# A change to a kernel

A Trainium2 kernel in raw Bass. Each change is traced through the code before it is run; then its result is given, and at the end why.

## The inputs

From the reference program:

~~~python
D_MODEL = 1024
BATCH = 1
SEQ = 1024
DEPTH = 2
N_META = 16
GRID_W = 64
N_MIXERS = 3
RMS_EPS = 1e-6
NA_HEADS = 16
NA_HEAD_DIM = D_MODEL // NA_HEADS
WIN_H = 8
WIN_W = 16
COL_QBLOCK = WIN_W
COL_KBLOCK = 2 * WIN_W
GQA_Q_HEADS = 16
GQA_KV_HEADS = 4
GQA_HEAD_DIM = D_MODEL // GQA_Q_HEADS
Q_BLOCK = 128
ROPE_THETA = 10000.0
ML_HEADS = 4
ML_QK_DIM = D_MODEL // (2 * ML_HEADS)
ML_V_DIM = D_MODEL // ML_HEADS
ML_CHUNK = 64
FFN_RAW = -(-8 * D_MODEL // 3)
FFN_HIDDEN = -(-FFN_RAW // 256) * 256
kernel_name = 'hybrid_natten_gqa_mlstm_encoder'
_drawn_inputs = setup_inputs
def setup_inputs(seed: int = 0) -> dict:
    key = jax.random.key(seed)
    ks = jax.random.split(key, 24)
    f32 = jnp.float32
    n_a = len(range(0, DEPTH, N_MIXERS))
    n_b = len(range(1, DEPTH, N_MIXERS))
    n_c = len(range(2, DEPTH, N_MIXERS))
    def w(k, shape, fan_in):
        return jax.random.normal(k, shape, f32) * (fan_in ** -0.5)
    def gain(k, shape):
        return 1.0 + 0.05 * jax.random.normal(k, shape, f32)
    gqa_cols = (GQA_Q_HEADS + 2 * GQA_KV_HEADS) * GQA_HEAD_DIM
    ml_cols = 2 * ML_HEADS * ML_QK_DIM + 2 * ML_HEADS * ML_V_DIM + 4 * ML_HEADS
    ib = 0.1 * jax.random.normal(ks[15], (n_c, 2, ML_HEADS), f32)
    fb = jnp.linspace(3.0, 6.0, ML_HEADS, dtype=f32) + 0.1 * jax.random.normal(ks[16], (n_c, 2, ML_HEADS), f32)
    c_gate_bias = jnp.stack([ib[:, 0], fb[:, 0], ib[:, 1], fb[:, 1]], axis=1)
    return {
        'x': jax.random.normal(ks[0], (BATCH, SEQ, D_MODEL), f32),
        'meta_tokens': jax.random.normal(ks[1], (N_META, D_MODEL), f32),
        'norm_mix': gain(ks[2], (DEPTH, D_MODEL)),
        'norm_ffn': gain(ks[3], (DEPTH, D_MODEL)),
        'norm_final': gain(ks[4], (D_MODEL,)),
        'a_w_qkv': w(ks[5], (n_a, D_MODEL, 3 * D_MODEL), D_MODEL),
        'a_rel_bias': 0.5 * jax.random.normal(ks[6], (n_a, NA_HEADS, 2 * WIN_H - 1, 2 * WIN_W - 1), f32),
        'a_meta_bias': 0.1 * jax.random.normal(ks[7], (n_a, NA_HEADS, N_META), f32),
        'a_w_o': w(ks[8], (n_a, D_MODEL, D_MODEL), D_MODEL),
        'b_w_qkv': w(ks[9], (n_b, D_MODEL, gqa_cols), D_MODEL),
        'b_q_norm': gain(ks[10], (n_b, GQA_HEAD_DIM)),
        'b_k_norm': gain(ks[11], (n_b, GQA_HEAD_DIM)),
        'b_w_o': w(ks[12], (n_b, D_MODEL, D_MODEL), D_MODEL),
        'c_w_in': w(ks[13], (n_c, D_MODEL, ml_cols), D_MODEL),
        'c_gate_bias': c_gate_bias,
        'c_out_norm': gain(ks[14], (n_c, ML_HEADS * ML_V_DIM)),
        'c_w_o': w(ks[17], (n_c, ML_HEADS * ML_V_DIM, D_MODEL), ML_HEADS * ML_V_DIM),
        'ffn_w1': w(ks[18], (DEPTH, D_MODEL, FFN_HIDDEN), D_MODEL),
        'ffn_w3': w(ks[19], (DEPTH, D_MODEL, FFN_HIDDEN), D_MODEL),
        'ffn_w2': w(ks[20], (DEPTH, FFN_HIDDEN, D_MODEL), FFN_HIDDEN),
    }
def setup_inputs(seed=0):
    import zlib
    import numpy as np
    out = dict(_drawn_inputs(seed))
    spreads = {}
    factors = {'norm_mix': 3.271, 'a_meta_bias': 8.0, 'b_q_norm': 8.0, 'b_k_norm': 8.0}
    for name, (base, spread) in spreads.items():
        noise = np.random.default_rng([zlib.crc32(name.encode()), seed]).standard_normal(out[name].shape)
        drawn = base * np.exp(spread * noise) if base else spread * noise
        out[name] = __import__('jax').numpy.asarray(drawn.astype(out[name].dtype))
    for name, factor in factors.items():
        out[name] = (out[name] * factor).astype(out[name].dtype)
    return out
~~~

## The kernel

This version passes the check below. Parts that the changes do not touch are left out, as marked.

~~~python
from contextlib import ExitStack
import numpy as np
import concourse.bass as bass
from concourse import mybir
from concourse.alu_op_type import AluOpType as ALU
F32 = mybir.dt.float32
F32R = mybir.dt.float32r
BF16 = mybir.dt.bfloat16
ACT = mybir.ActivationFunctionType
AX = mybir.AxisListType
P = 128
D = 1024
# ... lines 13 to 17 left out
CW = 348
TP = NB * CW
BANKS = [(NB, CW), (2, 512)]
# ... lines 21 to 34 left out
HD = 64
# ... lines 36 to 48 left out
NG = 4
GH = NH // NG
QB = 512
NBP = GH * GRID // (2 * QB)
KT = 9
STEPS = NBP * KT
MT = GH * GRID // P
# ... lines 56 to 62 stand in the diff
H_AT = [3, 5, 7, 10, 12, 14, 16, 19, 21, 23]
L_AT = [6, 13, 16, 22, 24]
RCP_AT = [1, 3]
# ... lines 66 to 91 left out
def build(nc, A, C, out):
    es = ExitStack()
    with es:
        def sem(name):
            return es.enter_context(nc.semaphore(name))
        def sb(name, shape, dt, stack=None):
            return (stack or es).enter_context(nc.sbuf_tensor(name, shape, dt))
# ... lines 99 to 104 left out
        PS = es.enter_context(nc.psum_tensor("PS", [P, 8, 512], F32))
        D0, D1 = 0, 3
        STAT_AT = [D1, D1, 5, D1]
        OB = (5, 3)
        wraw = sb("wraw", [P, 2, 512], F32)
        wh = sb("wh", [P, 2, 512], F32R)
# ... lines 111 to 116 stand in the diff
        gnb = sb("gnb", [P, 2], F32)
        ssx = sb("ssx", [P, 9], F32)
        ssv = sb("ssv", [P, 9], F32)
        ssy = sb("ssy", [P, 9], F32)
        sst = sb("sst", [P, 9], F32)
        with ExitStack() as st:
            sb("odd_operands", [P, QW + 2 * TW], F32R, st)
            vg = [sb("vg0", [P, KT, HD], F32, st), sb("vg1", [P, KT, HD], F32, st)]
            rcp = sb("rcp", [P, QB], F32, st)
            sb("uh_rest", [P, KC * TP - QW - 2 * TW - 2 * KT * HD - QB], F32, st)
            sb("odd_queries", [P, QW], F32R, st)
# ... lines 128 to 135 stand in the diff
            c22_ = sb("ffn0_block22", [P, 4, CW], F32, st)
            sb("uh_end", [P, 2 * TP - 4 * CW], F32, st)
            c11 = sb("ffn0_block11", [P, 4, CW], F32, st)
            sb("ul_middle", [P, 6 * TP - 4 * CW], F32, st)
            c21 = sb("ffn0_block21", [P, 4, CW], F32, st)
        uh = sb("uh", [P, KC, TP], F32R)
        ul = sb("ul", [P, KC, TP], F32R)
        with ExitStack() as st_h:
            h = sb("h", [P, KC, TP], F32, st_h)
            with ExitStack() as st:
# ... lines 146 to 148 left out
            with ExitStack() as st:
                with ExitStack() as st2:
                    sqf1 = sb("sqf1", [P, 2, GRID], F32, st2)
                at1 = sb("at1", [P, 2, GRID], F32, st)
                with ExitStack() as st2:
                    fin = sb("fin", [P, OUTS, D], F32, st2)
                with ExitStack() as st2:
# ... lines 156 to 163 left out
                with ExitStack() as st2:
# ... lines 165 to 169 left out
            with ExitStack() as st:
# ... lines 171 to 173 left out
                with ExitStack() as st2:
                    u30 = sb("u30", [P, CW], F32, st2)
                    c220 = sb("c220", [P, CW], F32, st2)
# ... lines 177 to 189 left out
            s1s = [ssq[:, 0:CW], ssq[:, 0:512]]
            u2s = [ssq[:, CW:2 * CW], ssq[:, 512:1024]]
# ... lines 192 to 196 left out
            def sum_part(l, t, i):
                if l:
                    return t[:, i, :, :]
                return t[:, 2:6, :].rearrange("p k t -> p (k t)")[:, 4 * CW * i:4 * CW * i + 4 * CW].rearrange(
                    "p (k c) -> p k c", c=CW)
# ... lines 202 to 212 left out
        with ExitStack() as st:
# ... lines 214 to 231 left out
        with ExitStack() as st:
            with ExitStack() as st2:
# ... lines 234 to 237 left out
            with ExitStack() as st2:
                pf = sb("pf", [P, PB, 2, QB], F32, st2)
# ... lines 240 to 242 left out
            with ExitStack() as st2:
                oh = sb("oh", [P, KC, GRID], F32R, st2)
            qc = sb("qc", [P, 2 * NG, GRID], F32, st)
            with ExitStack() as st2:
# ... lines 247 to 249 left out
            with ExitStack() as st2:
                sqw = sb("sqw", [P, 2, GRID], F32, st2)
            kvc = sb("kvc", [P, NG, TP], F32, st)
            y_gq = sb("y_gq", [P, QB], F32, st)
            epsx = sb("epsx", [P, QB], F32, st)
# ... lines 255 to 257 left out
            v_gq, r_gq = ssq[:, 0:QB], ssq[:, QB:2 * QB]
# ... lines 259 to 261 left out
            qx = [qx0[:, :], ulf[:, 0:QW]]
# ... lines 263 to 268 left out
        def raw(i):
            g, c = divmod(i, 3)
            return kvc[:, g, :] if c == 2 else qc[:, 2 * g + c, :]
# ... lines 272 to 285 left out
        s_un = sem("unit_multiplied")
# ... lines 287 to 328 left out
        U_NA, U_WO, U_FF, U_GQ = 0, [48, 300], [64, 316], 276
        G_NA, G_GQ = 1, 45
        G_WO, G_FF = [25, G_GQ], [34, G_GQ + 9]
        G_ST = [0, 33, G_GQ - 1, G_FF[1] - 1, G_FF[1] + 10]
        U_S = [U_FF[0] + 8, U_FF[1] + 8]
        U_L = [U_S[0] + OPS[0] * ITS, U_S[1] + OPS[1] * ITS]
        MADE = [0, U_GQ - U_S[0]]
# ... lines 336 to 341 left out
        w_kv = w_qkv_b[:, :, NH * HD:].rearrange("p k (s c) -> p k s c", s=2)
# ... lines 343 to 368 left out
        s_ol = sem("o_lo_part_made")
        s_osp0 = sem("o_parts_spilled")
        s_gc = sem("gqa_consts_loaded")
# ... lines 372 to 378 stand in the diff
        s_rl = [sem("turned_chunk_even_loaded"), sem("turned_chunk_odd_loaded")]
        s_ga = sem("head_squares_summed")
        s_va = sem("head_squares_taken")
        s_cn = sem("head_rstd_step")
        s_ro = sem("rope_parts_made")
        s_ra = sem("rope_added")
        s_vf = sem("v_scaled")
        s_sp = sem("head_rstd_spread")
        s_mt = sem("chunk_scaled")
# ... lines 388 to 390 left out
        s_vgh = sem("gqa_v_by_key")
        s_gqh = sem("gqa_hi_made")
        s_gql = sem("gqa_lo_made")
        s_mx = sem("max_scores_done")
        s_mr = sem("max_taken")
        s_mrow = sem("max_row_spread")
        s_mset = sem("max_row_set")
# ... lines 398 to 403 left out
        s_gs1 = sem("gqa_hi_parts")
# ... lines 405 to 433 left out
        def _(sp):
            def fetch(n, slot, src):
                if not (isinstance(n, int) and n < 2):
                    sp.wait_ge(s_wrd, n - 1)
                if len(src.shape) == 4:
                    dst = wraw[:, slot, :].rearrange("p (k s c) -> p k s c", s=2, c=HD)
# ... lines 440 to 512 left out
            sp.dma_start(ident[:, :], C["ident"]).then_inc(s_id, 16)
# ... lines 514 to 524 left out
            sp.dma_start(shifted[:, 0:NH * ARR * EW].rearrange("c (h n) -> h c n", h=NH),
                         bias_table.rearrange("h (b n) -> h b n", b=1).to_broadcast([NH, CB, ARR * EW])
                         ).then_inc(s_brow, 16)
            sp.dma_start(shifted[:, NH * ARR * EW:NH * ARR * EW + 1], ident[0:CB, P - 1:P],
# ... lines 529 to 554 left out
            def fetch_item(i):
                g, c = divmod(i, 3)
                if c < 2:
                    fetch_chunk(U_GQ + 2 * i, w_qkv_b, 2 * P * g + P * c)
# ... lines 559 to 561 left out
            def turn(i):
                sp.wait_ge(s_qraw, i + 1)
                if i >= 2:
                    sp.wait_ge(s_ra, i - 1)
# ... lines 566 to 604 left out
        def _(po):
            def split(n, slot, loads, w=512):
# ... lines 607 to 609 left out
                nc.gpsimd.tensor_tensor(wh[:, slot, 0:w], wraw[:, slot, 0:w],
                                        ones[:, 0:1].to_broadcast([P, w]), ALU.mult).then_inc(s_whi, 1)
# ... lines 612 to 744 left out
            def zero_odd():
# ... lines 746 to 748 left out
                for a in range(0, QW, GRID):
                    nc.gpsimd.tensor_copy(qx[1][64:P, a:a + GRID], zero[64:P, :]).then_inc(s_z1, 1)
# ... lines 751 to 761 left out
            po.wait_ge(s_un, U_GQ + 2 * ITEMS)
# ... lines 763 to 786 left out
            def lo_part(g, part):
                par = g % 2
                po.wait_ge(s_gqh, 5 * g + (part + 1))
                if part == 0:
                    nc.gpsimd.tensor_tensor(ks[par][64:128, 0:TP], kvc[0:64, g, :],
                                            ks[par][0:64, 0:TP].bitcast(F32), ALU.subtract).then_inc(s_gql, 1)
# ... lines 793 to 796 left out
                nc.gpsimd.tensor_tensor(qx[par][0:64, GRID * hh:GRID * hh + GRID], qc[r, 2 * g + c, :],
                                        qh[par][r, GRID * hh:GRID * hh + GRID].bitcast(F32),
                                        ALU.subtract).then_inc(s_gql, 1)
            for g in range(NG):
                for s in range(STEPS):
# ... lines 802 to 809 left out
                    if s in L_AT and g + 1 < NG:
                        po.wait_ge(s_pacc, PADD * n + min(kt, PADD))
                        lo_part(g + 1, L_AT.index(s))
                        po.wait_ge(s_gql, 5 * (g + 1) + L_AT.index(s) + 1)
# ... lines 814 to 816 left out
        def _(pe):
# ... lines 818 to 840 left out
            def dense_of_new_u(n, k, need, l=0, set_=D0):
                if need:
                    pe.wait_ge(s_df, need)
                xh, xl = chunks(u_hi[k]), chunks(u_lo[k])
                unit(n, 0, set_, xh, xl, range(0, 4), True, False, l, KC * k)
                if k != 2:
                    stat(k)
                unit(n + 1, 1, set_, xh, xl, range(4, 8), False, True, l, KC * k)
                if k == 2:
                    stat(k)
# ... lines 851 to 1034 left out
            def turn_x(f, i):
# ... lines 1036 to 1042 left out
                elif s >= 4:
                    pe.wait_ge(s_xra, min(s - 3, 13))
                for k in range(4):
                    mm = nc.tensor.transpose(PS[:, 4 + s % 4, k * n:(k + 1) * n],
                                             xt[0:n, i, 512 * f + k * P:512 * f + (k + 1) * P], ident[0:n, 0:n])
                mm.then_inc(s_xt, 1)
            for i in range(9):
                turn_x(0, i)
                if i == 5:
                    pe.wait_ge(s_graw, 80)
                    nc.tensor.transpose(PS[:, 0, 0:5 * KC], graw[:, :], ident[0:5 * KC, 0:5 * KC]).then_inc(s_gt, 1)
# ... lines 1054 to 1056 left out
            def filler(n, c, need):
# ... lines 1058 to 1063 left out
                for ti, (w, x) in enumerate(((a, uhc), (a, ulc), (b, uhc))):
                    for bk in range(NB):
                        mm = nc.tensor.matmul(PS[:, D0 + bk, 0:width(0, bk)], w,
                                              x[c][:, bk * CW:bk * CW + width(0, bk)],
# ... lines 1068 to 1094 left out
            def probs(p, v, vfills):
                for hd in range(2):
# ... lines 1097 to 1106 left out
                    elif v % 2:
# ... lines 1108 to 1110 left out
                    for c, a in enumerate(at_):
                        mm = nc.tensor.transpose(PS[:, 3 + hd, P * c:P * c + P], pb[:, n % 4, a:a + P], ident[:, :])
                    mm.then_inc(s_tf, 1)
            def v_fill(p, f, tiles_done):
# ... lines 1115 to 1122 left out
                for c, t in enumerate(range(4 * f, min(4 * f + 4, TILES))):
                    mm = nc.tensor.transpose(PS[:, 3 + f % 2, P * c:P * c + P], vt[:, t, :], ident[:, :])
# ... lines 1125 to 1157 left out
            for p in range(NPAIR):
                for v in range(9):
                    done = iter(range(sum(FILL_AT[:v]), 24))
                    def fill():
# ... lines 1162 to 1164 left out
                        elif k in O_FILL:
# ... lines 1166 to 1174 left out
                    elif p:
# ... lines 1176 to 1198 left out
            def head_sums(i, bank):
                c = i % 3
                pe.wait_ge(s_gc, 32)
                pe.wait_ge(s_qsq, i + 1)
                for j in range(3 if c == 2 else 2):
                    mm = nc.tensor.matmul(PS[32 * j:32 * j + 32, bank, 0:NT[j]], selb[:, c, :],
                                          sqb[:, i % 2, QB * j:QB * j + NT[j]], start=True, stop=True,
                                          skip_group_check=True)
                mm.then_inc(s_ga, 1)
# ... lines 1208 to 1211 left out
            def spread_chunk(g, c):
                n = 3 * g + (c + 1) % 3
                pe.wait_ge(s_grc, g + 1)
                if n:
                    pe.wait_ge(s_mt, n)
                mm = head_rstd(g, c, 0, PS[:, 6, :])
                mm = head_rstd(g, c, 1, PS[:, 7, :])
                if c == 2:
                    mm = head_rstd(g, c, 2, PS[:, 2, QB - NT[2]:QB])
                mm.then_inc(s_sp, 1)
            def qkv_item(i):
                g, c = divmod(i, 3)
# ... lines 1224 to 1229 stand in the diff
                    if part == 1:
                        if i > 1:
                            pe.wait_ge(s_va, taken(i - 2))
                        else:
                            pe.wait_ge(s_df, G_GQ)
                        done = 3 * max(g - 1, 0) if c < 2 else 3 * g - 1
                        if g and done:
                            pe.wait_ge(s_mt, done)
                        head_sums(i - 1, 6)
                    if g and c and part >= 2:
                        pe.wait_ge(s_va, taken(i - 1))
                        if c == 1:
# ... lines 1242 to 1259 stand in the diff
                mm.then_inc(s_mx, 1)
# ... lines 1261 to 1267 stand in the diff
            def p_sums(n):
                pe.wait_ge(s_dacc, DADD * (n + 1))
                pe.wait_ge(s_mset, 2 * min(n + 2, NBP * NG))
                for e in range(2):
                    nc.tensor.matmul(PS[64 * e:64 * e + 64, 4, :], ones[:, 0:HD], accd[:, e, :],
                                     start=True, stop=True).then_inc(s_sum, 1)
# ... lines 1274 to 1284 stand in the diff
                if n == 0:
                    if kt == 7:
                        pe.wait_ge(s_grc, NG)
                        pe.wait_ge(s_va, taken(ITEMS - 1))
                        head_rstd(last, 2, 2, PS[:, 3, 0:NT[2]]).then_inc(s_sp, 1)
                    return
                if kt in (6, 8):
                    half = (kt - 6) // 2
                    pe.wait_ge(s_gob, 2 * n)
                    if half:
                        pe.wait_ge(s_mt, 3 * last + 2 * n)
                    head_rstd(last, n - 1, half, PS[:, OB[(n - 1) % 2], :]).then_inc(s_sp, 1)
            def scores(s, e):
                n, kt = divmod(s, KT)
                g, bp = divmod(n, NBP)
                par = g % 2
                c, half = divmod(bp, 2)
# ... lines 1302 to 1307 stand in the diff
                    mm = nc.tensor.matmul(PS[:, 6 + e, :], k[:, P * kt:P * kt + P], q[:, q0:q0 + QB],
                                          start=(i == 0), stop=(i == 1))
                mm.then_inc(s_sc, 1)
            def p_v(s):
# ... lines 1312 to 1316 left out
                if kt == 0 and 1 <= n <= 4:
                    pe.wait_ge(s_mt, 3 * (NG - 1) + 2 * n - 1)
                for e in range(2):
# ... lines 1320 to 1345 stand in the diff
                last = n == NBP * NG - 1
                if bp == 0 and kt == 0:
                    pe.wait_ge(s_vgh, 3 * g + 3)
# ... lines 1349 to 1353 left out
                if kt == ROW_AT[0] + 1 and bp in V_AT and g + 1 < NG:
                    pe.wait_ge(s_mset, 2 * n + 3)
                    v_by_key(g + 1, V_AT.index(bp))
# ... lines 1357 to 1359 left out
                if bp == NBP - 1 and kt == 0 and not last:
                    pe.wait_ge(s_gql, 5 * g + 10)
                    pe.wait_ge(s_gqh, 5 * g + 10)
                if kt < BT and not last:
                    tile_max(n + 1, kt)
                if n < 4:
                    late_spread(n, kt)
                if kt == ROW_AT[0] and not last:
                    if n:
                        pe.wait_ge(s_grcp, 2 * n)
                    max_row(n + 1, 0)
                if kt == ROW_AT[1] and not last:
                    pe.wait_ge(s_mset, 2 * n + 3)
                    if bp in V_AT and g + 1 < NG:
                        pe.wait_ge(s_vgh, 3 * g + (4 + V_AT.index(bp)))
                    max_row(n + 1, 1)
# ... lines 1376 to 1386 left out
            for i in range(8):
# ... lines 1388 to 1392 left out
                for f in range(2):
                    for c in range(4):
                        mm = nc.tensor.transpose(PS[:, F_BANK[i % 4][f], P * c:P * c + P],
                                                 hg[:, 4 * f + c, tile_tokens(i)], ident[:, :])
                    mm.then_inc(s_ft, 1)
        @block.scalar
        def _(act):
            def squares(k, m, buf, sem_, need):
# ... lines 1401 to 1407 left out
                if k == 4:
                    nc.scalar.activation(hg[:, m, :], h[:, m, 0:GRID], ACT.Copy,
                                         scale=gains[:, 4, m:m + 1]).then_inc(s_hg, 1)
                if k < 4:
                    if k == 2 and m >= 6:
                        act.wait_ge(s_un, U_GQ)
                    nc.scalar.activation(u_hi[k][:, m, 0:t], h[:, m, 0:t], ACT.Copy,
# ... lines 1415 to 1419 left out
            def ffn(l):
# ... lines 1421 to 1426 left out
                def block_hi(i):
                    b11_, b12_, b21_, b22_ = blocks[l]
                    nc.scalar.activation(t_hi[l][i], (b11_, b22_, b12_, b21_)[i], ACT.Copy).then_inc(s_tbh, 1)
                def hi(n, o, r):
                    act.wait_ge(s_un, n + (o - ring))
                    nc.scalar.activation(whr[l][(o + 1) % ring], rb[l][r], ACT.Copy).then_inc(s_xhi, 1)
# ... lines 1433 to 1436 left out
                def snap(n, o, q):
                    act.wait_ge(s_un, n + o)
                    nc.scalar.activation(s1s[l], PS[:, QBANK[l][q][0], 0:cw], ACT.Copy).then_inc(s_snap, 1)
                def g_hi(b, c, g):
                    act.wait_ge(s_gm, c)
                    nc.scalar.activation(g2h[l][g][:, b, tok], at[l][:, b, tok], ACT.Copy).then_inc(s_gh, 1)
# ... lines 1443 to 1472 left out
                for k in range(KC):
                    for e in range(2):
                        dst = ((b11_, b12_), (b21_, b22_))[k // 4][e]
                        nc.scalar.activation(dst[:, k % 4, :], h[:, k, cw * e:cw * e + cw], ACT.Copy,
# ... lines 1477 to 1579 left out
            def x_squares(f, i):
# ... lines 1581 to 1585 left out
                elif i < 8:
# ... lines 1587 to 1589 left out
            def first_hi(m):
                nc.scalar.activation(uh[:, m, :], h[:, m, :], ACT.Copy,
# ... lines 1592 to 1598 left out
            for i in (4, 6, 7):
                act.wait_ge(s_xt, 10 + i)
                nc.scalar.activation(x_rows(i), PS[:, 4 + (9 + i) % 4, :].rearrange(
                    "p (k r c) -> p k r c", c=HR, r=ROWS), ACT.Copy).then_inc(s_xca, 1)
# ... lines 1603 to 1616 left out
            def key_order(p):
# ... lines 1618 to 1622 left out
                nc.scalar.activation(grid, ssq[:, 0:GRID].rearrange("p (j r c) -> p r j c", j=NJ, c=CB),
                                     ACT.Copy).then_inc(s_kn, 1)
                for row in (0, ROWS + 1):
                    for c0 in (8, 32):
                        nc.scalar.activation(kp[:, COLS * row + c0:COLS * row + c0 + META],
                                             ssq[:, GRID:T], ACT.Copy).then_inc(s_kn, 1)
# ... lines 1629 to 1635 left out
            def t_copy(p, v, hd):
                n = TILES * p + 2 * v + hd
                act.wait_ge(s_tf, n + 1)
                if v == 8:
                    act.wait_ge(s_pv, 5 * p)
                    nc.scalar.activation(pm[:, hd, :], PS[:, 3 + hd, 0:P], ACT.Copy).then_inc(s_th, 1)
# ... lines 1642 to 1645 left out
                elif p:
                    act.wait_ge(s_pv, 5 * (p - 1) + j + 3)
                nc.scalar.activation(pt[:, j % 2, hd, :, P * x:P * x + P],
                                     PS[:, 3 + hd, :].rearrange("p (c n) -> p c n", n=P), ACT.Copy).then_inc(s_th, 1)
            def o_copy(p, i):
# ... lines 1651 to 1655 left out
                nc.scalar.activation(dst[:, 512 * i:512 * i + n], PS[:, 5, 0:n], ACT.Copy).then_inc(s_ob, 1)
# ... lines 1657 to 1661 left out
            def v_copy3(p, f):
# ... lines 1663 to 1665 left out
                nc.scalar.activation(vx[:, 4 * f:4 * f + n, :], PS[:, 3, 0:P * n].rearrange("p (t d) -> p t d", t=n),
                                     ACT.Copy).then_inc(s_vca, 1)
# ... lines 1668 to 1703 left out
            def take_raw(i):
# ... lines 1705 to 1708 left out
                set_ = D1 if i % 2 else D0
                act.wait_ge(s_un, U_GQ + 2 * i + 2)
                nc.scalar.activation(banks(raw(i)[:, 0:n], l), PS[:, set_:set_ + nb, 0:cw], ACT.Copy,
# ... lines 1712 to 1714 left out
                nc.scalar.activation(banks(sqb[:, i % 2, 0:n], l), PS[:, set_:set_ + nb, 0:cw],
                                     ACT.Square).then_inc(s_qsq, 1)
# ... lines 1717 to 1720 left out
                nc.scalar.activation(y_gq[0:96, :], v_gq[0:96, :], ACT.Sqrt).then_inc(s_gsr, 1)
            def set_max(n, e):
                g, bp = divmod(n, NBP)
# ... lines 1724 to 1730 stand in the diff
                    nc.scalar.activation(ks[par][0:64, 0:TP], kvc[0:64, g, :], ACT.Copy).then_inc(s_gqh, 1)
                elif n == 1:
                    nc.scalar.activation(kx[par][0:64, 0:T], kvc[0:64, g, 0:T], ACT.Copy).then_inc(s_gs1, 1)
                else:
                    hh, half = divmod(n - 2, 2)
                    c, e = divmod(hh, 2)
                    if hh % 2 == 0 and half == 0:
                        act.wait_ge(s_mt, final(g, c))
                    q = slice(64 * half, 64 * half + 64)
                    nc.scalar.activation(qh[par][q, GRID * hh:GRID * hh + GRID], qc[64 * e:64 * e + 64, 2 * g + c, :],
                                         ACT.Copy).then_inc(s_gs1 if half == 0 else s_gqh, 1)
            def v_copy(g, par, f):
                act.wait_ge(s_vt, 3 * g + f + 1)
                n = min(4, KT - 4 * f)
                w = P if n == 4 else META
# ... lines 1746 to 1752 stand in the diff
                c, half = divmod(bp, 2)
                cols = slice(QB * half + a, QB * half + a + w)
                return nc.scalar.activation(oh[:, 2 * g + c, cols], ob2[:, c, cols], ACT.Copy)
# ... lines 1756 to 1769 left out
            for i in range(ITEMS):
# ... lines 1771 to 1777 left out
                if i == 4:
                    for n in range(2):
                        hi_part(0, 0, n)
# ... lines 1781 to 1799 stand in the diff
                exp(s, 1)
                if s == 1:
                    head_root(NG - 1)
                if kt in ROW_AT and n < NBP * NG - 1:
                    set_max(n + 1, ROW_AT.index(kt))
                if g + 1 < NG:
                    if at_ in H_AT:
                        hi_part(g + 1, (g + 1) % 2, H_AT.index(at_))
                    if kt == ROW_AT[0] + 1 and bp in V_AT:
                        v_copy(g + 1, (g + 1) % 2, V_AT.index(bp))
                if kt == O_HI_AT and n:
                    act.wait_ge(s_gob, 2 * n)
                    o_hi(n - 1, 0, QB).then_inc(s_goh, 1)
            for part in range(2):
                act.wait_ge(s_gob, 2 * (NBP * NG - 1) + part + 1)
                o_hi(NBP * NG - 1, part * QB // 2, QB // 2).then_inc(s_goh, 1)
# ... lines 1816 to 1821 left out
            for i in range(8):
# ... lines 1823 to 1825 left out
                nc.scalar.activation(fin[:, i % OUTS, 0:512], PS[:, F_BANK[i % 4][0], :], ACT.Copy,
                                     scale=ssv[:, i:i + 1]).then_inc(s_fca, 1)
        @block.vector
        def _(dve):
# ... lines 1830 to 1857 left out
            def rsqrt(k, buf):
# ... lines 1859 to 1863 left out
                if k == 2:
                    dve.wait_ge(s_df, G_GQ)
                    for j in range(3):
                        rows = slice(32 * j, 32 * j + 32)
                        nc.vector.tensor_scalar(epsx[rows, 0:NT[j]], rstd[rows, QB * j:QB * j + NT[j]], EPS, None,
# ... lines 1869 to 1872 left out
            def add_to_h(m, set_, need_sem, need, l):
# ... lines 1874 to 1876 left out
                nc.vector.tensor_tensor(hm, PS[:, set_:set_ + nb, 0:cw], hm, ALU.add).then_inc(s_df, 1)
            def ffn(l):
# ... lines 1879 to 1892 left out
                def taken(b, set_):
                    tt(banks(a_[:, b, tok], l), PS[:, set_:set_ + nb, 0:cw], banks(rstd[:, tok], l), ALU.mult, s_df)
                def gated(b, c, set_):
                    dve.wait_ge(s_sr, k0 + c)
                    tt(banks(a_[:, b, tok], l), PS[:, set_:set_ + nb, 0:cw], banks(a_[:, b, tok], l), ALU.mult, s_gm)
# ... lines 1898 to 1954 left out
                def down(m, set_, sem_, need, done):
                    dve.wait_ge(sem_, need)
                    hm = banks(h[:, m, tok], l)
                    tt(hm, PS[:, set_:set_ + nb, 0:cw], hm, ALU.add, done)
# ... lines 1959 to 2031 left out
            nc.vector.memset(PS[:, :, width(0, 2):CW], 0.0).then_inc(s_pad, 1)
# ... lines 2033 to 2081 left out
            nc.vector.tensor_copy(rstd[:, GRID:TP], PS[:, D0 + 2, CW:CW + TP - GRID]).then_inc(s_df, 1)
            dve.wait_ge(s_rb, 2)
            dve.wait_ge(s_df, 1)
            def take_q(p):
# ... lines 2086 to 2088 left out
                nc.vector.scalar_tensor_tensor(banks(q2[:, p % 2, 0:TP]), PS[:, D0:D0 + NB, 0:CW], -HD ** -0.5,
                                               banks(rstd[:, :]), op0=ALU.mult, op1=ALU.mult).then_inc(s_df, 1)
            def take_k(p):
                dve.wait_ge(s_un, 6 * p + 4)
                dve.wait_ge(s_kn, 5 * p)
                set_ = D0 if p else D1
                nc.vector.tensor_tensor(banks(ssq[:, :]), PS[:, set_:set_ + NB, 0:CW], banks(rstd[:, :]),
                                        ALU.mult).then_inc(s_df, 1)
            def take_v(p):
                dve.wait_ge(s_un, 6 * p + 6)
                dve.wait_ge(s_vs, 12 * p)
                nc.vector.tensor_tensor(banks(vals[:, :]), PS[:, D0:D0 + NB, 0:CW], banks(rstd[:, :]),
# ... lines 2101 to 2172 left out
            nc.vector.tensor_scalar(gnb[:, 0:1], gnb[:, 0:1], HD ** -0.5, None, ALU.mult).then_inc(s_gnb, 1)
# ... lines 2174 to 2178 left out
            def zero_even():
                nc.vector.memset(y_gq[:, :], 0.0).then_inc(s_z0, 1)
                dve.wait_ge(s_z0, 1)
                for a in range(0, QW, QB):
                    nc.vector.tensor_copy(qx[0][64:P, a:a + QB], y_gq[64:P, :]).then_inc(s_z0, 1)
# ... lines 2184 to 2189 left out
                for a, n in ((0, QB), (QB, QB), (GRID, META)):
                    nc.vector.tensor_scalar(kx[0][64:65, a:a + n], y_gq[64:65, 0:n], 1.0, None,
                                            ALU.add).then_inc(s_z0, 1)
            def take_sums(i, bank):
# ... lines 2194 to 2197 left out
                nc.vector.scalar_tensor_tensor(v_gq[0:64, :], PS[0:64, bank, :], 1.0 / HD,
                                               epsx[0:64, :] if c == 0 else v_gq[0:64, :], op0=ALU.mult,
                                               op1=ALU.add).then_inc(s_va, 1)
                if c == 2:
                    nc.vector.scalar_tensor_tensor(v_gq[64:96, 0:NT[2]], PS[64:96, bank, 0:NT[2]], 1.0 / HD,
                                                   epsx[64:96, 0:NT[2]], op0=ALU.mult,
                                                   op1=ALU.add).then_inc(s_va, 1)
            def head_rsqrt(g, step):
# ... lines 2206 to 2215 left out
                elif step == 2:
                    nc.vector.tensor_tensor(v, v, y, ALU.mult).then_inc(s_cn, 1)
                elif step == 3:
# ... lines 2219 to 2222 left out
            def rope(i):
                kv = i % 3 == 2
                q, n = (slice(0, 64), TP) if kv else (slice(0, P), GRID)
                turned[i % 2] += 16 * ROTS[i % 3]
                dve.wait_ge(s_rl[i % 2], turned[i % 2])
                if i == 0:
                    dve.wait_ge(s_rope, 32)
                a, b = raw(i)[q, 0:n], arot[q, i % 2, 0:n]
                nc.vector.tensor_tensor(b, b, sinb[q, 0:n], ALU.mult).then_inc(s_ro, 1)
                nc.vector.tensor_tensor(a, a, cosb[q, 0:n], ALU.mult).then_inc(s_ro, 1)
                dve.wait_ge(s_ro, 2 * i + 2)
                nc.vector.tensor_tensor(a, a, b, ALU.add).then_inc(s_ra, 1)
            def scale_v(g):
                dve.wait_ge(s_qraw, 3 * g + 3)
                nc.vector.tensor_tensor(kvc[64:P, g, :], kvc[64:P, g, :], rstd[64:P, :], ALU.mult).then_inc(s_vf, 1)
            def scale_chunk(g, c):
                dve.wait_ge(s_sp, 3 * g + (c + 1) % 3 + 1)
                dve.wait_ge(s_ra, 3 * g + c + 1)
                q = slice(0, 64) if c == 2 else slice(0, P)
                a = raw(3 * g + c)[q, 0:GRID].rearrange("p (b n) -> p b n", b=2)
                if c < 2:
                    nc.vector.tensor_tensor(a, a, PS[q, 6:8, :], ALU.mult).then_inc(s_mt, 1)
# ... lines 2245 to 2247 left out
                nc.vector.tensor_tensor(kvc[q, g, GRID:TP], kvc[q, g, GRID:TP],
                                        PS[q, 2, QB - NT[2]:QB], ALU.mult).then_inc(s_mt, 1)
            def scale_late(n, half):
                last = NG - 1
                if n == 0:
                    dve.wait_ge(s_sp, 3 * last + 1)
                    dve.wait_ge(s_ra, ITEMS)
                    nc.vector.tensor_tensor(kvc[0:64, last, GRID:TP], kvc[0:64, last, GRID:TP],
                                            PS[0:64, 3, 0:NT[2]], ALU.mult).then_inc(s_mt, 1)
# ... lines 2257 to 2259 left out
                a = raw(3 * last + n - 1)[q, QB * half:QB * half + QB]
                nc.vector.tensor_tensor(a, a, PS[q, OB[(n - 1) % 2], :], ALU.mult).then_inc(s_mt, 1)
            def lo_part(part):
                dve.wait_ge(s_gqh, part + 1)
                if part == 0:
                    nc.vector.tensor_tensor(ks[0][64:128, 0:TP], kvc[0:64, 0, :],
                                            ks[0][0:64, 0:TP].bitcast(F32), ALU.subtract).then_inc(s_gql, 1)
                    return
                hh = part - 1
                c, e = divmod(hh, 2)
                r = slice(64 * e, 64 * e + 64)
# ... lines 2271 to 2286 stand in the diff
                    scale_v(g - 1)
# ... lines 2288 to 2301 stand in the diff
                if n:
                    dve.wait_ge(s_sum, 2 * n)
                nc.vector.tensor_tensor(accd[:, :, :], pf[:, (first + KT - 3) % PB, :, :],
                                        pf[:, (first + KT - 2) % PB, :, :], ALU.add).then_inc(s_dacc, 1)
# ... lines 2306 to 2313 left out
            def invert_sums(n, part):
                cols = slice(part * QB // 2, part * QB // 2 + QB // 2)
                dve.wait_ge(s_sum, 2 * (n + 1))
                nc.vector.reciprocal(rcp[:, cols], PS[:, 4, cols]).then_inc(s_grcp, 1)
            def o_part(n, part):
                g, bp = divmod(n, NBP)
                c, half = divmod(bp, 2)
                cols = slice(part * QB // 2, part * QB // 2 + QB // 2)
                a = QB * half + cols.start
                dve.wait_ge(s_gpv, 2 * KT * (n + 1))
                if bp == 0:
                    dve.wait_ge(s_osp, 16 * g)
# ... lines 2326 to 2334 stand in the diff
                        take_max(n + 1, kt)
# ... lines 2336 to 2341 stand in the diff
                            scale_late(0, 0)
                            scale_v(NG - 1)
                    if kt == 0 and n:
# ... lines 2345 to 2353 left out
            for part in range(2):
                invert_sums(NBP * NG - 1, part)
                o_part(NBP * NG - 1, part)
            for part in range(2):
                cols = slice(QB + part * QB // 2, QB + (part + 1) * QB // 2)
                dve.wait_ge(s_goh, NBP * NG + part)
# ... lines 2360 to 2374 left out
def tables():
# ... lines 2376 to 2393 left out
    sec = HD // 2
    freqs = (1.0 / (np.float32(10000.0) ** (np.arange(0, sec, 2, dtype=np.float32) / np.float32(sec)))).astype(np.float32)
    d = np.arange(P) % HD
# ... lines 2397 to 2405 left out
    return {
        "ident": np.eye(P, dtype=np.float32),
# ... lines 2408 to 2430 left out
~~~

## The check

Each version is built for the chip and then run in the instruction-level simulator with its race detector on. The run must end, and the outputs must be finite and agree with the reference within bounds. A version can fail by a data race, a semaphore race, a deadlock, NaN or inf, wrong values, a read of memory that it has not written, or a refusal by the build. The simulator fills memory that was never written with NaN and refuses most reads of bytes that still belong to an earlier tile.

## Change 1, to the kernel above

~~~diff
--- before.py
+++ after.py
@@ -56,7 +56,9 @@
 BT = MT // NBP
 QW = GH * GRID
 ITEMS = 3 * NG
-L0_AT = [7, 7, 8, 8, 8]
+L0_AT = [5, 8, 10, 10, 11]
+MAX0_AT = {8: (0, 1, 2, 3), 11: (4, 5, 6, 7)}
+MAX0_SET = {8: 3, 11: 0}
 NT = [QB, QB, TP - GRID]
 ROTS = [8, 8, 4]
 V_AT = [1, 2, 3]
@@ -111,6 +113,9 @@
         wl = sb("wl", [P, 2, 512], F32R)
         rstd = sb("rstd", [P, TP], F32)
         ssq = sb("ssq", [P, TP], F32)
+        nmx = sb("nmx", [P, BT], F32R)
+        with ExitStack() as st:
+            ident_r = sb("ident_r", [P, P], F32R, st)
         ident = sb("ident", [P, P], F32)
         ones = sb("ones", [P, P], F32)
         gains = sb("gains", [P, 5, KC], F32)
@@ -128,8 +133,6 @@
             accp = sb("accp", [P, 2, QB], F32, st)
             accd = sb("accd", [P, 2, QB], F32, st)
             ob2 = sb("ob2", [P, 2, GRID], F32, st)
-            ident_r = sb("ident_r", [P, P], F32R, st)
-            nmx = sb("nmx", [P, BT], F32R, st)
         with ExitStack() as st:
             c12 = sb("ffn0_block12", [P, 4, CW], F32, st)
             sb("uh_middle", [P, 6 * TP - 4 * CW], F32, st)
@@ -372,7 +375,6 @@
         s_z0 = sem("even_operands_cleared")
         s_z1 = sem("odd_operands_cleared")
         s_vg = sem("last_v_tile_cleared")
-        s_idr = sem("rounded_ident_made")
         s_vx = sem("eps_of_tokens_made")
         s_qraw = sem("raw_qkv_taken")
         s_qsq = sem("raw_qkv_squared")
@@ -1224,6 +1226,8 @@
                 set_ = D1 if i % 2 else D0
                 if i > 1:
                     pe.wait_ge(s_qsq, i - 1)
+                if i == 9:
+                    pe.wait_ge(s_mr, 4)
                 for part in range(4):
                     unit(U_GQ + 2 * i + part // 2, part // 2, set_, uhc, ulc, range(2 * part, 2 * part + 2),
                          part == 0, part == 3, 0 if c == 2 else 1, done=part % 2 == 1, mixed=True)
@@ -1242,18 +1246,19 @@
                             spread_chunk(g - 1, 2 if part == 2 else 0)
                         elif part == 2:
                             spread_chunk(g - 1, 1)
-            dense_of_new_u(U_GQ, 2, G_GQ - 2, 1)
-            for i in range(1, ITEMS):
-                qkv_item(i)
+                    if i in MAX0_AT:
+                        if part == 0:
+                            pe.wait_ge(s_qsq, i)
+                            pe.wait_ge(s_gqh, 5)
+                            pe.wait_ge(s_gs1, 5)
+                            pe.wait_ge(s_gql, 1)
+                        tile_max(0, MAX0_AT[i][part], MAX0_SET[i])
             def tile_max(n, i, set_=0):
                 g, bp = divmod(n, NBP)
                 par = g % 2
                 c, half = divmod(bp, 2)
                 q0 = GRID * (2 * c + i // 4) + QB * half + P * (i % 4)
-                if n:
-                    pe.wait_ge(s_mr, BT * n + i)
-                elif i >= 2:
-                    pe.wait_ge(s_mr, i - 1)
+                pe.wait_ge(s_mr, BT * n + i)
                 for j, k0 in enumerate((0, CW, T - CW)):
                     mm = nc.tensor.matmul(PS[:, set_ + j, 0:CW], qh[par][:, q0:q0 + P],
                                           ks[par][:, k0:k0 + CW], start=True, stop=True)
@@ -1261,7 +1266,7 @@
             def max_row(n, e):
                 pe.wait_ge(s_mr, BT * n + 4 * (e + 1))
                 for i in range(4):
-                    mm = nc.tensor.matmul(PS[:, 4, P * i:P * i + P],
+                    mm = nc.tensor.matmul(PS[:, 4 if n else 6 + e, P * i:P * i + P],
                                           nmx[:, 4 * e + i:4 * e + i + 1].to_broadcast([P, P]),
                                           ident_r[:, :], start=True, stop=True)
                 mm.then_inc(s_mrow, 1)
@@ -1274,11 +1279,11 @@
             def v_by_key(g, f):
                 pe.wait_ge(s_mt, final(g, 2))
                 pe.wait_ge(s_vf, g + 1)
-                if g or f:
+                if g:
                     pe.wait_ge(s_vgh, 3 * g + f)
                 for i, t in enumerate(range(4 * f, min(4 * f + 4, KT))):
                     w = P if t < KT - 1 else META
-                    mm = nc.tensor.transpose(PS[0:w, 4, P * i:P * i + P], kvc[:, g, P * t:P * t + w], ident[:, :])
+                    mm = nc.tensor.transpose(PS[0:w, 4 if g else f, P * i:P * i + P], kvc[:, g, P * t:P * t + w], ident[:, :])
                 mm.then_inc(s_vt, 1)
             def late_spread(n, kt):
                 last = NG - 1
@@ -1302,6 +1307,8 @@
                 q0 = GRID * (2 * c + e) + QB * half
                 if s:
                     pe.wait_ge(s_gex, 2 * s - 1 + e)
+                else:
+                    pe.wait_ge(s_mset, e + 1)
                 for i, (k, q) in enumerate(((ks[par], qh[par]), (kx[par], qx[par]))):
                     if kt == 0 and i:
                         pe.wait_ge(s_mset, 2 * n + e + 1)
@@ -1320,26 +1327,17 @@
                     nc.tensor.matmul(PS[64 * e:64 * e + 64, OB[n % 2], :], vg[par][:, kt, :],
                                      pf[:, s % PB, e, :], start=(kt == 0), stop=(kt == KT - 1),
                                      skip_group_check=True).then_inc(s_gpv, 1)
+            dense_of_new_u(U_GQ, 2, G_GQ - 2, 1)
+            for i in range(1, ITEMS):
+                qkv_item(i)
+            pe.wait_ge(s_mt, 3 * (NG - 1))
+            max_row(0, 0)
+            max_row(0, 1)
+            for f in range(3):
+                v_by_key(0, f)
+            head_sums(ITEMS - 1, 3)
             pe.wait_ge(s_z0, 17)
             pe.wait_ge(s_gql, 5)
-            pe.wait_ge(s_gqh, 5)
-            pe.wait_ge(s_gs1, 5)
-            pe.wait_ge(s_qsq, ITEMS - 1)
-            for i in range(BT):
-                if i == 1:
-                    pe.wait_ge(s_qsq, ITEMS)
-                    pe.wait_ge(s_mt, 3 * (NG - 1))
-                tile_max(0, i, 5 * (i % 2))
-                if 1 <= i <= 3:
-                    v_by_key(0, i - 1)
-                if i == 1:
-                    head_sums(ITEMS - 1, 3)
-                if i == 4:
-                    pe.wait_ge(s_idr, 1)
-                    pe.wait_ge(s_vgh, 3)
-                    max_row(0, 0)
-            pe.wait_ge(s_mset, 1)
-            max_row(0, 1)
             for s in range(NG * STEPS):
                 n, kt = divmod(s, KT)
                 g, bp = divmod(n, NBP)
@@ -1724,7 +1722,7 @@
                 c, half = divmod(bp, 2)
                 q0 = GRID * (2 * c + e) + QB * half
                 act.wait_ge(s_mrow, 2 * n + e + 1)
-                nc.scalar.activation(qx[g % 2][64:65, q0:q0 + QB], PS[64:65, 4, :], ACT.Copy).then_inc(s_mset, 1)
+                nc.scalar.activation(qx[g % 2][64:65, q0:q0 + QB], PS[64:65, 4 if n else 6 + e, :], ACT.Copy).then_inc(s_mset, 1)
             def hi_part(g, par, n):
                 if n == 0:
                     act.wait_ge(s_mt, final(g, 2))
@@ -1746,7 +1744,7 @@
                 if n < 4:
                     act.wait_ge(s_vg, 2)
                 nc.scalar.activation(vg[par][0:w, 4 * f:4 * f + n, :],
-                                     PS[0:w, 4, 0:P * n].rearrange("p (t d) -> p t d", t=n)[:, :, HD:P],
+                                     PS[0:w, 4 if g else f, 0:P * n].rearrange("p (t d) -> p t d", t=n)[:, :, HD:P],
                                      ACT.Copy).then_inc(s_vgh, 1)
             def o_hi(n, a, w):
                 g, bp = divmod(n, NBP)
@@ -1781,19 +1779,19 @@
                 if i in (5, 6):
                     for n in range(4 * i - 18, 4 * i - 14):
                         hi_part(0, 0, n)
-            for f in range(3):
-                v_copy(0, 0, f)
             act.wait_ge(s_z0, 17)
             set_max(0, 0)
             set_max(0, 1)
+            for f in range(3):
+                v_copy(0, 0, f)
             for s in range(NG * STEPS):
                 n, kt = divmod(s, KT)
                 g, bp = divmod(n, NBP)
                 at_ = s % STEPS
                 if s == 0:
                     act.wait_ge(s_ga, ITEMS)
-                if s == 2:
-                    act.wait_ge(s_ra, ITEMS)
+                if s in (2, 3):
+                    act.wait_ge(s_ra, ITEMS - 3 + s)
                 if at_ == 3 and g == 0:
                     act.wait_ge(s_z1, 11)
                 exp(s, 0)
@@ -2271,16 +2269,29 @@
                 nc.vector.tensor_tensor(qx[0][0:64, GRID * hh:GRID * hh + GRID], qc[r, c, :],
                                         qh[0][r, GRID * hh:GRID * hh + GRID].bitcast(F32),
                                         ALU.subtract).then_inc(s_gql, 1)
+            def take_max(n, i, set_=0):
+                dve.wait_ge(s_mx, BT * n + i + 1)
+                if n:
+                    dve.wait_ge(s_mrow, 2 * n)
+                nc.vector.tensor_reduce(nmx[:, i:i + 1], PS[:, set_:set_ + 3, 0:CW], AX.XY, ALU.max,
+                                        negate=True).then_inc(s_mr, 1)
             for i in range(1, ITEMS):
                 g, c = divmod(i, 3)
+                maxima = MAX0_AT.get(i, ())
+                for tile in maxima[0:1]:
+                    take_max(0, tile, MAX0_SET[i])
                 take_sums(i - 1, 6)
                 if i == 1:
                     zero_even()
                 if c == 0:
                     for step in range(5):
                         head_rsqrt(g - 1, step)
+                for tile in maxima[1:2]:
+                    take_max(0, tile, MAX0_SET[i])
                 if g and c:
                     scale_chunk(g - 1, 2 if c == 1 else 1)
+                for tile in maxima[2:]:
+                    take_max(0, tile, MAX0_SET[i])
                 rope(i - 1)
                 if g and c == 1:
                     scale_chunk(g - 1, 0)
@@ -2288,14 +2299,6 @@
                 for part in range(5):
                     if L0_AT[part] == i:
                         lo_part(part)
-            dve.wait_ge(s_un, U_GQ + 2 * ITEMS)
-            nc.vector.tensor_copy(ident_r[:, :], ident[:, :]).then_inc(s_idr, 1)
-            def take_max(n, i, set_=0):
-                dve.wait_ge(s_mx, BT * n + i + 1)
-                if n:
-                    dve.wait_ge(s_mrow, 2 * n)
-                nc.vector.tensor_reduce(nmx[:, i:i + 1], PS[:, set_:set_ + 3, 0:CW], AX.XY, ALU.max,
-                                        negate=True).then_inc(s_mr, 1)
             def sum_last_full(n):
                 first = KT * n
                 dve.wait_ge(s_gex, 2 * (first + KT - 1))
@@ -2326,9 +2329,6 @@
                 dve.wait_ge(s_grcp, 2 * n + part + 1)
                 nc.vector.tensor_tensor(ob2[:, c, a:a + QB // 2], PS[:, OB[n % 2], cols], rcp[:, cols],
                                         ALU.mult).then_inc(s_gob, 1)
-            for i in range(BT):
-                take_max(0, i, 5 * (i % 2))
-            rope(ITEMS - 1)
             for n in range(NBP * NG):
                 for kt in range(KT):
                     if kt < BT and n + 1 < NBP * NG:
@@ -2336,6 +2336,8 @@
                     if n == 0:
                         if kt == 0:
                             take_sums(ITEMS - 1, 3)
+                        if kt == 1:
+                            rope(ITEMS - 1)
                         if 2 <= kt <= 6:
                             head_rsqrt(NG - 1, kt - 2)
                         if kt == 7:
~~~

### Trace

1. The diff, hunk by hunk.
- Constants: `L0_AT` becomes `[5, 8, 10, 10, 11]`. `MAX0_AT` puts max tiles 0–3 in item 8 (banks 3–5) and tiles 4–7 in item 11 (banks 0–2).
- SBUF: `nmx` becomes permanent. `ident_r` is allocated in a stack that closes at once, just before `ident`. Both leave the overlay after `ob2`.
- `s_idr` goes.
- PE `qkv_item`: item 9 waits `s_mr` 4, and tile maxima are interleaved with the parts.
- `tile_max` always waits `s_mr >= BT*n+i`. `max_row` uses bank 6+e for n=0. `v_by_key` uses bank f for g=0.
- `scores` at s=0 waits `s_mset` e+1.
- The PE prologue is rewritten.
- ACT: banks follow, `set_max` goes before `v_copy`, and the `s_ra` wait is split over s=2 and s=3.
- DVE: `take_max` moves into the item loop, the identity copy goes, and `rope(11)` moves to n=0, kt=1.

2. Sizes. GH=4, GRID=1024 and QB=512 give NBP=4, MT=32, BT=8. TP=1044, NT[2]=20, ITEMS=12. Eight tiles are issued: 4 in item 8 and 4 in item 11.

3. Who writes `ident_r`? Its stack closes before `ident = sb("ident", [P, P], F32)`, which has the same shape and element size, so both names take the same 512 bytes per partition. `sp.dma_start(ident...)` fills them, and the x transposes on PE already depend on `ident`. The values 0 and 1 need no rounding. Would the build demand a producer with a rounded dtype? No printed line shows such a check, and the Trainium skill does not say. This stays a residual risk. `nmx` adds 32 bytes, and its writer is still `tensor_reduce` under its own name.

4. Operands of tile 0 in item 8. PE waits `s_gqh` 5, `s_gs1` 5 and `s_gql` 1. ACT runs `hi_part` n=0,1 at i=4, 2–5 at i=5 and 6–9 at i=6. `s_gqh` comes from n=0 and the four half-1 parts (5). `s_gs1` comes from n=1 and the four half-0 parts (5). `lo_part(0)` runs at DVE i=5 and waits `s_gqh` 1, which ACT gives at i=4. Scaled K is ready at DVE i=4, as `hi_part` needs. `tile_max` reads only `qh` and `ks`, so the later `qx` parts are not needed yet.

5. Banks of tiles 0–3. Item 7 used banks 3 and 4. `pe.wait_ge(s_qsq, i)` with i=8 means its squares have been taken. Item 8 itself accumulates in banks 0–2, so its open groups are untouched. Item 9 reuses banks 3 and 4 after `s_mr` 4.

6. Can item 8 deadlock?
- PE: unit, tile 0, unit, head_sums(7), tile 1 (needs `s_mr` 1), unit, wait `s_va`, spread, tile 2 (`s_mr` 2), unit, tile 3 (`s_mr` 3).
- DVE: take 0, take_sums(7), take 1, scale_chunk(1,1), takes 2 and 3, rope(7).
- Part 1 waits `s_mt` 3·2−1=5, reached in DVE iteration 7. Every PE wait on DVE names an act whose own input was issued earlier. No cycle.

7. Item 11 has the same shape, with tiles 4–7 in banks 0–2. Item 10 held banks 0 and 1, and `s_qsq` 11 frees them. Bank 2 held `spread_chunk(2, 2)` in columns 492–511. Could DVE still be reading it? `spread_chunk(2, 0)` in item 10 waits `s_mt` 7, which is chunk (2,2) scaled, before item 11 begins.

8. Do the 348-column tiles dirty columns that matter? If `unit` for item 11 writes only `width(0, 2)` columns of bank 5, four padding columns keep scores instead of zeros. `o_copy` already reads `PS[:, 5, 0:n]` from 512-wide attention output, so that bank's padding was not kept at zero by the printed lines. The scores are finite, `tile_max` stops at T, and `v_by_key` takes META keys of the last tile. How `exp` treats rows past META is left out. The suspicion has no printed failure.

9. New prologue.
- `s_mt` 9 means scale_chunk(2,1) has read banks 6 and 7. `max_row(0, e)` waits `s_mr` 4 and 8 and writes banks 6 and 7.
- `v_by_key(0, f)` writes banks 0–2; `s_mr` 8 has already shown the last read of tile 7. Dropping the `s_vgh` wait is harmless, since each f has its own bank.
- `head_sums(11, 3)` waits `s_qsq` 12 itself, which frees banks 3–5.
- The removed `s_gqh`, `s_gs1` and `s_qsq` waits stand in item 8 and `head_sums`; `s_z0` 17 and `s_gql` 5 remain.

10. First scores. Banks 6 and 7 are read by `set_max(0, e)`. `scores(0, e)` waits `s_mset` e+1. ACT needs `s_mrow` e+1 and `s_z0`, both available without scores.

11. Does `tile_max(1, 0)` overwrite banks 0–2 before ACT copies V? The loop has `pe.wait_ge(s_vgh, 3 * g + 3)` at bp=0, kt=0, ahead of `tile_max(n + 1, kt)`. Closed. DVE then overwrites `nmx` only after `s_mrow` 2, so both rows have been made.

12. ACT order: set_max 0, 1, then V copies 0–2. PE issues max_row 0, 1 and then v_by_key without waiting for ACT, so both sides advance. `vg` lies over `uh`, and the copies wait `s_vt`, issued on PE after all projection matmuls.

13. Late `rope(11)`. It reads `arot` slot 1, while rope(10) uses slot 0. ACT waits `s_ra` 11 at s=2 and 12 at s=3. The overlay of `pf` and `arot` is left out; the split suits `pf` slot 2 over `arot` slot 0 only. `rope(11)` needs `take_max(1, 1)` first, whose PE tile at s=1 does not need exp(3). No cycle is visible. `scale_late(0, 0)` waits `s_ra` 12 at kt=7.

14. `s_gql` has two incrementing engines. DVE makes 1–5; Pool's group-1 increments wait on probability additions, which follow scores issued after PE saw `s_gql` 5. The L0 parts at 8, 10, 10, 11 all come before that. No ambiguous wait.

15. Names: `tile_max` is defined before the items are issued, now that the calls have moved down, and `take_max` is defined before its loop. `s_idr` has no printed user left.

16. Weighing. No printed line gives a certain fault. The riskiest new access is `tile_max(1, 0)` over the V transposes in banks 0–2, closed by the `s_vgh` wait. The remaining doubts are the aliased `ident_r` without a rounding producer (H) and the unseen `pf` overlay (B). The forecast is that the version will pass.

Verdict before the run: it passes the check (chance of passing: 75 in 100).

### Result

The version read memory that it had not written, or went out of bounds.

~~~text
RuntimeError: Attempt to read data for sbuf tensor ident_r (id: 12) accessed memory that's potentially conflicting with
  - ident (line 100, 
~~~

## Trying a fix

The message calls the read tensor `ident_r`, id 12; `line 100` belongs to the `ident` entry, after which the text is cut. The change closes the stack of `ident_r` just before the equally large `ident` is allocated, so the 128 float32 words are shared. Only the DMA into `ident` fills them, while `max_row` reads `ident_r`; the change removed its `tensor_copy`. Equal bytes do not make `ident` a writer of `ident_r`, which step 3 assumed. The repair supplies separate bytes, a rounded write and its semaphore. The old place after `ob2` costs no permanent space: 8192 words precede it in the overlay of `ul`, whose 8352 words leave 160. The copy therefore waits for the last projection unit. `nmx` has its own bytes and writer, so it stays permanent.

~~~diff
--- before.py
+++ after.py
@@ -115,6 +115,4 @@
         ssq = sb("ssq", [P, TP], F32)
         nmx = sb("nmx", [P, BT], F32R)
-        with ExitStack() as st:
-            ident_r = sb("ident_r", [P, P], F32R, st)
         ident = sb("ident", [P, P], F32)
         ones = sb("ones", [P, P], F32)
@@ -134,4 +132,5 @@
             accd = sb("accd", [P, 2, QB], F32, st)
             ob2 = sb("ob2", [P, 2, GRID], F32, st)
+            ident_r = sb("ident_r", [P, P], F32R, st)
         with ExitStack() as st:
             c12 = sb("ffn0_block12", [P, 4, CW], F32, st)
@@ -376,4 +375,5 @@
         s_z1 = sem("odd_operands_cleared")
         s_vg = sem("last_v_tile_cleared")
+        s_idr = sem("rounded_ident_made")
         s_vx = sem("eps_of_tokens_made")
         s_qraw = sem("raw_qkv_taken")
@@ -1332,4 +1332,5 @@
                 qkv_item(i)
             pe.wait_ge(s_mt, 3 * (NG - 1))
+            pe.wait_ge(s_idr, 1)
             max_row(0, 0)
             max_row(0, 1)
@@ -2300,4 +2301,6 @@
                     if L0_AT[part] == i:
                         lo_part(part)
+            dve.wait_ge(s_un, U_GQ + 2 * ITEMS)
+            nc.vector.tensor_copy(ident_r[:, :], ident[:, :]).then_inc(s_idr, 1)
             def sum_last_full(n):
                 first = KT * n
~~~

The copy writes `ident_r` under its own name after every projection has finished reading `ul`, and `s_idr` orders both `max_row` calls behind it. Vector reaches the copy after taking all eight maxima, while Tensor has already issued item 11, so the new wait adds no cycle. The overlay ends at word 8320 of 8352. What remains is a hidden second fault, chiefly the late `rope(ITEMS - 1)` beside the unseen `pf` overlay. A pass is more likely than not. Chance of passing: 72 in 100.

The patched version passed the check.

The run confirms that separate bytes, the rounded copy and `s_idr` cure the fault; it was not run on a chip. The forecast's "every projection" is too wide: `s_un` 300 covers the units up to QKV item 11, while `U_WO[1]` and `U_FF[1]` start at 300 and 316. The patch takes back the removal of the copy and its semaphore: `max_row(0, 0)` and the V transposes behind it wait for Vector's copy. No run tested the hunks singly.

## Why change 1 failed

The deciding rule comes from the stated check and the message: most reads, that of `ident_r` in `max_row` among them, must match the tensor that owns the bytes. Before the change, the Vector copy wrote under the name `ident_r`, in bytes apart from those of `ident`, and `s_idr` held `max_row(0, 0)` behind it.

A chip would likely not be harmed by the unpatched version (not run). The bytes hold the identity, whose 0 and 1 need no rounding, and PE transposes had used `ident` long before. On that reading the patch only satisfies the check: its copy hands `max_row` the same values.

The trace in hindsight. Step 3 went wrong. It computed the overlap correctly, then carried the doubt only as a possible refusal by the build over rounding. The stated check refuses most reads of bytes that still belong to an earlier tile, and that condition was never tested.

Step 15 looked for remaining users of `s_idr` but not for a remaining writer of the buffer that it guarded.

Step 16 named `tile_max(1, 0)` as the riskiest new access, but the aliased operand was the riskier one. Its sentence that no printed line gives a certain fault was false under the stated check: the printed allocation, the DMA into `ident` and the read of `ident_r` in `max_row` give it.

The recounts in steps 4 to 7 hold: five increments each of `s_gqh` and `s_gs1`, `s_mt` 5 and 7. The patched version keeps the new tile schedule and banks. Step 13's unseen overlay of `pf` was a doubt, not a named fault, and the patched version passes with it.

To carry over. When a change aliases two SBUF names and drops the copy between them, look for a write under the name that is read. Equal bytes at the same address do not satisfy this checker.
